# A change to a kernel

A Trainium2 kernel in raw Bass. Each change is traced through the code before it is run; then its result is given, and at the end why.

## The inputs

From the reference program:

~~~python
D_MODEL = 1024
BATCH = 1
SEQ = 256
DEPTH = 2
DEC_BATCH = 8
DEC_SEQ = 1
PAST_LEN = 2048
PAGE_SIZE = 128
N_A_LAYERS = DEPTH // 2
N_B_LAYERS = DEPTH - N_A_LAYERS
N_DENSE = (DEPTH + 1) // 2
N_MOE = DEPTH // 2
POOL_WINDOWS = (2, 4, 8, 16)
N_POOL_GROUPS = len(POOL_WINDOWS)
POOL_GROUP = D_MODEL // N_POOL_GROUPS
POOL_STATE = max(POOL_WINDOWS) - 1
ATTN_GROUPS = ((128, 1), (512, 4), (2048, 16))
N_ATTN_GROUPS = len(ATTN_GROUPS)
N_KV_HEADS = 16
HEAD_DIM = D_MODEL // N_KV_HEADS
N_Q_HEADS = N_ATTN_GROUPS * N_KV_HEADS
MAX_WINDOW = max(w for w, _ in ATTN_GROUPS)
BLK = 128
ROPE_THETA = 10000.0
D_FF = 2816
N_EXPERTS = 8
TOP_K = 2
D_FF_EXPERT = 3584
EPS = 1e-6
kernel_name = "yoco_pool_dilated_attn_step"
_drawn_inputs = setup_inputs
def setup_inputs(seed: int = 0) -> dict:
    key = jax.random.key(seed)
    ks = iter(jax.random.split(key, 48))
    D = D_MODEL
    def nrm(shape, scale=1.0):
        return scale * jax.random.normal(next(ks), shape, jnp.float32)
    def gain(shape):
        return 1.0 + 0.05 * nrm(shape)
    kv_buf = min(MAX_WINDOW, PAST_LEN)
    kv_width = N_KV_HEADS * HEAD_DIM
    return {
        "x_prompt": nrm((BATCH, SEQ, D)),
        "x_sample": nrm((DEC_BATCH, DEC_SEQ, D)),
        "state_pool": nrm((DEC_BATCH, N_A_LAYERS, POOL_STATE, D)),
        "cache_k": nrm((DEC_BATCH, kv_buf, N_KV_HEADS, HEAD_DIM)),
        "cache_v": nrm((DEC_BATCH, kv_buf, N_KV_HEADS, HEAD_DIM)),
        "c_prompt": nrm((BATCH, D)),
        "c_sample": nrm((DEC_BATCH, D)),
        "ada_mix_w": nrm((DEPTH, D, 3 * D), 0.5 * D ** -0.5),
        "ada_mix_b": nrm((DEPTH, 3 * D), 0.02),
        "g_pre_mix": gain((DEPTH, D)),
        "g_post_mix": gain((DEPTH, D)),
        "pool_w": nrm((N_A_LAYERS, N_POOL_GROUPS, POOL_GROUP, POOL_GROUP), POOL_GROUP ** -0.5),
        "pool_scale": 1.0 + 0.1 * nrm((N_A_LAYERS, D)),
        "g_kv": gain((D,)),
        "w_kv": nrm((D, 2 * kv_width), D ** -0.5),
        "w_q": nrm((N_B_LAYERS, D, N_Q_HEADS * HEAD_DIM), D ** -0.5),
        "w_o": nrm((N_B_LAYERS, kv_width, D), kv_width ** -0.5),
        "ada_ffn_w": nrm((DEPTH, D, 3 * D), 0.5 * D ** -0.5),
        "ada_ffn_b": nrm((DEPTH, 3 * D), 0.02),
        "g_pre_ffn": gain((DEPTH, D)),
        "g_post_ffn": gain((DEPTH, D)),
        "ffn_w1": nrm((N_DENSE, D, D_FF), D ** -0.5),
        "ffn_w3": nrm((N_DENSE, D, D_FF), D ** -0.5),
        "ffn_w2": nrm((N_DENSE, D_FF, D), D_FF ** -0.5),
        "router_w": nrm((N_MOE, D, N_EXPERTS), D ** -0.5),
        "router_b": nrm((N_MOE, N_EXPERTS), 0.01),
        "moe_w1": nrm((N_MOE, N_EXPERTS, D, D_FF_EXPERT), D ** -0.5),
        "moe_w3": nrm((N_MOE, N_EXPERTS, D, D_FF_EXPERT), D ** -0.5),
        "moe_w2": nrm((N_MOE, N_EXPERTS, D_FF_EXPERT, D), D_FF_EXPERT ** -0.5),
    }
def setup_inputs(seed=0):
    import zlib
    import numpy as np
    out = dict(_drawn_inputs(seed))
    spreads = {}
    factors = {'router_b': 3.006}
    for name, (base, spread) in spreads.items():
        noise = np.random.default_rng([zlib.crc32(name.encode()), seed]).standard_normal(out[name].shape)
        drawn = base * np.exp(spread * noise) if base else spread * noise
        out[name] = __import__('jax').numpy.asarray(drawn.astype(out[name].dtype))
    for name, factor in factors.items():
        out[name] = (out[name] * factor).astype(out[name].dtype)
    return out
~~~

## The kernel

This version passes the check below. Parts that the changes do not touch are left out, as marked.

~~~python
from contextlib import ExitStack
import concourse.bass as bass
from concourse import mybir
F32 = mybir.dt.float32
F32R = mybir.dt.float32r
I32 = mybir.dt.int32
ALU = mybir.AluOpType
ACT = mybir.ActivationFunctionType
X = mybir.AxisListType.X
P = 128
D = 1024
KC = D // P
T = 256
# ... lines 14 to 19 stand in the diff
H, HD = 16, 64
WIN = (2, 4, 8, 16)
STATE = 15
FF = 2816
FB = FF // P
NE = 8
# ... lines 26 to 37 left out
def _lay():
    at = 0
    for name, n in (("cos", NT), ("sin", NT), ("mask", NG * 256), ("cnt", 4 * 16), ("ident", P), ("rot", P),
                    ("before", P), ("ones", P), ("iota", SLOTS * PASSES), ("tri", NE * NE), ("eps", 1), ("slot", 4), ("head", H)):
# ... lines 42 to 52 left out
def slab_plan():
    plan = []
    ada = [[("ada", s, r, 4, c, 512) for c in range(0, 3 * D, 512) for r in (0, 4)] for s in range(4)]
    plan += ada[0] + ada[1]
    for c in range(0, FF, 256):
        plan += [("w1", 0, 0, KC, c, 256), ("w3", 0, 0, KC, c, 256)]
    for c in range(0, D, 256):
        plan += [("w2", 0, r, min(8, FB - r), c, 256) for r in range(0, FB, 8)]
    plan += ada[2]
    lin = [("wq", 0, 0, KC, c, 256) for c in range(0, NG * D, 256)]
    lin += [("wkv", 0, 0, KC, c, 256) for c in range(0, 2 * D, 256)]
    plan += lin[0:PAIRS]
    for c in range(LIN):
        plan += lin[c + PAIRS:c + PAIRS + 1]
        plan += [("ck", t, 0, 2, 0, D) for t in range(0, NB * NG, 2) if tile_at(t) // 2 == c]
    plan += [("cv", t, 0, 2, 0, D) for t in range(0, NB * NG, 2)]
    plan += [("wo", 0, 0, KC, c, 256) for c in range(0, D, 256)]
    plan += ada[3]
    return plan
def yoco_step(nc, w, o):
    plan = slab_plan()
    first = {}
    for n, item in enumerate(plan):
# ... lines 76 to 78 left out
    split = [n for n, item in enumerate(plan) if item[0] not in ("ck", "cv", "ada")]
    order = {n: i for i, n in enumerate(split)}
    firsts = {}
    for i, n in enumerate(split):
        firsts.setdefault(plan[n][:2], i)
    NSPLIT = len(split)
    ada_order = {n: i for i, n in enumerate(n for n, item in enumerate(plan) if item[0] == "ada")}
# ... lines 86 to 92 left out
    with ExitStack() as ctx:
# ... lines 94 to 104 left out
        def sem(name):
            return ctx.enter_context(nc.semaphore(name))
        wide = [ctx.enter_context(nc.psum_tensor(f"wide{i}", [P, 1024], F32)) for i in range(4)]
        bank = [wide[i // 2][:, 512 * (i % 2):512 * (i % 2 + 1)] for i in range(8)]
# ... lines 109 to 117 left out
        cos, sin, ident, rot, before, ones, iota = (cst(n) for n in ("cos", "sin", "ident", "rot", "before", "ones", "iota"))
        one1 = ones[:, 0:1]
        eps1 = cst("eps")
# ... lines 121 to 123 left out
        xT = sb("xT", [P, KC, NT])
        hT = sb("hT", [P, KC, NT])
        mT = sb("mT", [P, KC, NT])
        tT = sb("tT", [P, KC, NT])
        ada = sb("ada", [P, 4, 24, 1 + NB])
# ... lines 129 to 134 left out
        tHi = over("tHi", "tT", 0, [P, KC, NT], F32R)
        mLo = over("mLo", "mT", 0, [P, KC, NT], F32R)
        hLo = over("hLo", "hT", 0, [P, KC, NT], F32R)
        shared = sb("shared", [P, 4 * NT])
        arow = shared[:, 0:1024].rearrange("p (a n) -> p a n", a=2)
# ... lines 140 to 145 stand in the diff
        flag = sb("flag", [P, 1], I32)
        PHASE = 12840
        phase = sb("phase", [P, PHASE])
        def at(offset, *shape):
            n = 1
# ... lines 151 to 161 left out
        EXT = STATE + T
        xtok = at(0, 3, D)
        crow = at(3072, D)
        strow = at(4096, D)
# ... lines 166 to 174 left out
        pstate = at(0, D)
# ... lines 176 to 179 left out
        BLK = QEND + 2 * D
        kT = at(0, KC, NT)
        qT = at(KC * NT, NG * KC, NT)
        vtok = at(QEND, 2, D)
        ktok = at(QEND, 2, D)
        k_prod = [at(QEND + D * i, D) for i in range(2)]
        q_hi = over("q_hi", "phase", BLK, [P, D], F32R)
        rawT = at(BLK + D, 4, NT)
        rot_a = at(BLK + D + 4 * NT, NT)
        s_soft = at(BLK + D, 387)
        sm = [at(BLK + 1152 * i, NG, 384) for i in range(2)]
        woT = at(0, KC, NT)
        hflat = hT[:, :, :].rearrange("p a b -> p (a b)")
        tflat = tT[:, :, :].rearrange("p a b -> p (a b)")
        mflat = mT[:, :, :].rearrange("p a b -> p (a b)")
        vraw = hT
        q_lo = over("q_lo", "shared", 0, [P, D], F32R)
# ... lines 197 to 201 left out
        k_own = [std[:, 0:P], std[:, P:2 * P], rstd[:, 0:P]]
        s_stat = rstd[:, P:P + 4]
        pnewb = rstd[:, P + 4:2 * P + 4]
        new_rows = mflat[0:64, 0:D]
        sv_own = mflat[:, 1056:1056 + D]
# ... lines 207 to 209 left out
        htok = at(0, 3, D)
        x2tok = at(3072, 3, D)
        gtok = at(6144, 2, D)
        xe_hi = over("xe_hi", "phase", 8192, [P, KC, SLOTS], F32R)
        xe_lo = over("xe_lo", "phase", 9216, [P, KC, SLOTS], F32R)
        xg = hflat[:, 0:D]
        ye = mflat[:, 0:D]
        gsel = mflat[0:1 + NB, D:D + P]
        grow = at(10240, D)[0:1 + NB, :]
        upT_hi = [over(f"upT_hi{i}", "tT", 1024 * i, [P, 4, P], F32R) for i in range(2)]
        upT_lo = [over(f"upT_lo{i}", "tT", 1024 * i + 512, [P, 4, P], F32R) for i in range(2)]
# ... lines 221 to 237 left out
        back = ring[:, 0:3, :].rearrange("p a (b n) -> p (a b) n", n=D)
        fout = ring[:, 3:6, 0:D]
        x_rows = [nc.dram_tensor(f"x_rows{i}", (n, D), F32).ap() for i, n in enumerate(ROWS)]
        y_rows = [nc.dram_tensor(f"y_rows{i}", (n, D), F32).ap() for i, n in enumerate(ROWS)]
# ... lines 242 to 250 left out
            "in_const", "in_vec", "in_x", "in_state", "in_pool", "in_router"))
        act_step, dve_step, pool_step = sem("act_step"), sem("dve_step"), sem("pool_step")
        vec_turned, vec_read = sem("vec_turned"), sem("vec_read")
        c_silu, c_turned, c_read = sem("c_silu"), sem("c_turned"), sem("c_read")
        x_turned, x_taken = sem("x_turned"), sem("x_taken")
# ... lines 256 to 261 stand in the diff
        fup_silu, fup_done = sem("fup_silu"), sem("fup_done")
        fdn_taken = sem("fdn_taken")
        lin_raw, rot_summed, rot_done = sem("lin_raw"), sem("rot_summed"), sem("rot_done")
        kv_turned, kv_taken = sem("kv_turned"), sem("kv_taken")
        pair_ready = sem("pair_ready")
        qr_turned, qr_hi, qr_taken, picked, q_spread, k_used, k_halved, k_summed, s_turned = (sem(n) for n in (
# ... lines 268 to 292 left out
        def slab_source(item):
            name, k, r, nr, c, ncol = item
            a = {"ada": lambda: (w["ada_mix_w"], w["ada_ffn_w"])[k % 2][k // 2], "w1": lambda: w["ffn_w1"][0],
# ... lines 296 to 308 left out
        def expert_source(e, m, j, half):
            if m == 2:
                rows = slice(512 * j + 256 * half, 512 * j + 256 * (half + 1))
# ... lines 312 to 328 left out
        def _(sp):
# ... lines 330 to 335 left out
            for i, name in enumerate(("g_pre_mix", "g_post_mix", "g_pre_ffn", "g_post_ffn")):
# ... lines 337 to 342 left out
            def slab_free(m):
# ... lines 344 to 347 left out
                elif item_is(m, "ada"):
# ... lines 349 to 351 left out
            for n, item in enumerate(plan):
# ... lines 353 to 367 left out
            def experts(e, c, first=False):
                for k, (m, j, half) in enumerate(eslabs):
# ... lines 370 to 385 left out
            for q, n in enumerate((P, P, NB)):
# ... lines 387 to 391 left out
        def _(pe):
# ... lines 393 to 400 left out
            pe.transpose(bank[0][:, 0:96], vrow1[:, :], ident[0:96, 0:96])
            pe.transpose(bank[0][:, 96:176], vrow2[:, :], ident[0:80, 0:80]).then_inc(vec_turned, 1)
            pe.wait_ge(c_silu, 1)
            for k in range(KC):
                mm = pe.transpose(bank[1][:, 9 * k:9 * k + 9], crow[0:9, P * k:P * (k + 1)], ident[0:9, 0:9])
            mm.then_inc(c_turned, 1)
            pe.wait_ge(in_x, 32)
            for k in range(KC):
# ... lines 409 to 411 left out
                for c, n in ((0, P), (1, P), (2, NB)):
                    mm = pe.transpose(b[:, c * P:c * P + n], xtok[0:n, c, P * k:P * (k + 1)], ident[0:n, 0:n])
                mm.then_inc(x_turned, 1)
            pe.wait_ge(in_state, 16)
            for k in range(KC):
                if k >= 2:
                    pe.wait_ge(st_taken, k - 1)
                pe.transpose(bank[4 + k % 2][:, 0:120], strow[0:120, P * k:P * (k + 1)], ident[0:120, 0:120])\
# ... lines 420 to 428 left out
            def ada_product(s, j):
# ... lines 430 to 432 left out
                for half in range(2):
                    n = first[("ada", s)] + 2 * j + half
# ... lines 435 to 437 left out
                                       start=(half == 0), stop=(half == 1))
                    mm.then_inc(ada_used, 1)
                if j >= 1:
                    ada_columns(s, j - 1)
            def norm_sum(i):
# ... lines 443 to 450 stand in the diff
                for i in range(KC):
                    g, m = i // 2, i % 2
                    if i >= 2:
                        pe.wait_ge(pool_taken, i - 1)
                    for k in range(2):
                        mm = pe.matmul(bank[i % 2][:, 0:NT], poolw[:, g, k, P * m:P * (m + 1)], tT[:, 2 * g + k, :],
                                       start=(k == 0), stop=(k == 1))
                    mm.then_inc(pool_summed, 1)
                for k in range(KC):
                    mm = pe.transpose(bank[4 + k // 4][0:STATE + NB, P * (k % 4):P * (k % 4 + 1)], hT[:, k, T - STATE:NT], ident)
                mm.then_inc(ps_turned, 1)
# ... lines 462 to 529 left out
            def query_rows(g):
# ... lines 531 to 533 left out
                for j in range(KC):
                    mm = pe.matmul(bank[6 + j // 4][32 * g:32 * (g + 1), P * (j % 4):P * (j % 4 + 1)], qT[:, g * KC + j, NT - 32:NT], ident,
                                   start=True, stop=True)
                mm.then_inc(qr_turned, 1)
            def spread(t):
                g = t // NB
                rows = slice(32 * g, 32 * (g + 1))
# ... lines 541 to 565 left out
            def sample_weights():
# ... lines 567 to 571 left out
                pe.matmul(bank[5][:, 0:P], pnewb, ident, start=True, stop=True).then_inc(pn_spread, 1)
# ... lines 573 to 733 left out
            for q in range(2):
                cols = slice(512 * q, 512 * (q + 1))
                pe.matmul(bank[4 + q][:, :], gsel[:, :], grow[:, cols], start=True, stop=True)
                mm = pe.matmul(bank[6 + q][0:NB, :], ident[0:1 + NB, 1:1 + NB], grow[:, cols], start=True, stop=True)
# ... lines 738 to 740 left out
            def turn_rows(e, c, ahead):
# ... lines 742 to 744 left out
                for k in range(KC):
                    mm = pe.transpose(bank[k // 4][:, P * (k % 4):P * (k % 4 + 1)], xg[:, P * k:P * (k + 1)], ident)
                    if k % 4 == 3:
                        mm.then_inc(xe_turned, 1)
            def expert(e, c, last):
# ... lines 750 to 762 left out
                def turn(j):
                    pe.wait_ge(up_ready, count(FCH, j + 2))
                    pe.wait_ge(upT_ready, count(FCH, j + 1))
                    for i in range(4):
                        mm = pe.transpose(bank[5][:, SLOTS * i:SLOTS * (i + 1)], up[0:SLOTS, P * i:P * (i + 1)], ident[0:SLOTS, 0:SLOTS])
                    mm.then_inc(up_turned, 1)
                def down(j, between=None):
# ... lines 770 to 773 left out
                    for half in range(2):
                        hi, lo = weights(2, j, half, 2)
                        for i in range(2):
                            for q in range(2):
                                cols = slice(512 * q, 512 * (q + 1))
# ... lines 779 to 807 left out
        def _(act):
            steps = [0]
            def link(ins):
                steps[0] += 1
                ins.then_inc(act_step, 1)
                act.wait_ge(act_step, steps[0])
# ... lines 814 to 830 left out
            act.wait_ge(in_vec, 16 * 10)
            act.activation(crow[0:9, :], crow[0:9, :], ACT.Silu).then_inc(c_silu, 1)
            act.wait_ge(in_const, 32)
            act.activation(ident_r[:, :], ident, ACT.Copy)
            def norm(i, src):
                for hf, ks in enumerate(HALVES):
# ... lines 837 to 843 stand in the diff
                    act.activation(mT[:, i, :], bank[i % 2][:, 0:NT], ACT.Copy, scale=vec2[:, 72 + i:73 + i]).then_inc(pool_taken, 1)
            def pool_state_out():
                act.wait_ge(ps_turned, 1)
                for k in range(2):
                    ins = act.activation(pstate[0:STATE + NB, 512 * k:512 * (k + 1)], bank[4 + k][0:STATE + NB, :], ACT.Copy)
                ins.then_inc(ps_rows, 1)
# ... lines 850 to 852 left out
            for j in range(6):
                ada_rows(0, j)
                if j == 0:
                    norm(0, xT)
            for j in range(6):
                ada_rows(1, j)
                if j == 2:
                    pool_out()
                    norm(1, mT)
                    pool_state_out()
                if j == 4:
                    norm(2, xT)
            highs(firsts[("w1", 0)] + PAIRS)
            act.wait_ge(out_done, 32)
            def operand_high(n, out, src):
                for hf, ks in enumerate(HALVES):
                    act.wait_ge(h_ready, 2 * n - 1 + hf)
                    act.activation(out[:, ks, :], src[:, ks, :], ACT.Copy).then_inc(act_hi, 1)
            operand_high(1, tHi, hT)
# ... lines 872 to 890 left out
            for j in range(6):
                ada_rows(2, j)
                if j == 0:
                    norm(3, mT)
                if j == 2:
                    norm(4, xT)
            i_lin, i_wo = firsts[("wq", 0)], firsts[("wo", 0)]
            highs(i_lin + 1)
            operand_high(2, tHi, hT)
            highs(i_lin + PAIRS)
            def query_high(g):
                rows = slice(32 * g, 32 * (g + 1))
# ... lines 903 to 906 left out
            def pick(t):
                rows = slice(32 * (t // NB), 32 * (t // NB + 1))
# ... lines 909 to 911 left out
                act.activation(q_pick[rows, t % 2, :], ident[rows, col:col + 1].to_broadcast([32, P]), ACT.Copy).then_inc(picked, 1)
# ... lines 913 to 917 left out
            for c in range(LIN):
                act.wait_ge(pair_used, i_lin + c + 1)
                for m in range(2):
                    src = bank[2 * (c % 2) + m][:, 0:NT]
                    r = 2 * c + m
                    if c >= LIN - 4:
                        act.activation(vraw[:, r - 2 * (LIN - 4), :], src, ACT.Copy).then_inc(lin_raw, 1)
# ... lines 925 to 927 left out
                    act.activation(rawT[:, r % 4, :], src, ACT.Copy, scale=(SCALE if c < 4 * NG else 1.0)).then_inc(lin_raw, 1)
                if c == 4 * NG - 1:
                    operand_high(3, tHi, hT)
# ... lines 931 to 937 left out
                if c == LIN - 2:
# ... lines 939 to 941 left out
                    act.activation(s_soft, s_soft, ACT.Exp, bias=s_stat[:, 0:1], accum_out=s_stat[:, 1:2]).then_inc(s_exp, 1)
# ... lines 943 to 962 left out
            def whole_exp(p, n):
# ... lines 964 to 966 left out
                act.activation(sm[n][:, :, 0:T], wide[n][:, 0:768].rearrange("p (g k) -> p g k", g=NG), ACT.Exp,
                               bias=p_stat[:, p % 2, 0, 2 * n:2 * n + 1], accum_out=p_stat[:, p % 2, 1, 2 * n:2 * n + 1]).then_inc(a_exp, 1)
            def early_exp(p, n):
# ... lines 970 to 972 left out
                act.activation(sm[n][:, :, T:T + P], bank[4 + n][:, 0:384].rearrange("p (g k) -> p g k", g=NG), ACT.Exp,
                               bias=p_stat[:, p % 2, 0, 2 * n + 1:2 * n + 2], accum_out=p_stat[:, p % 2, 1, 2 * n + 1:2 * n + 2]).then_inc(a_exp, 1)
# ... lines 975 to 979 left out
            for p in range(KC + 2):
# ... lines 981 to 983 left out
                if p == 1:
                    act.wait_ge(sv_summed, 1)
                    act.wait_ge(n_rows, 32)
                    act.activation(hLo[:, :, T:NT], small[:, :, :], ACT.Copy).then_inc(sv_hi, 1)
# ... lines 988 to 994 left out
                if p >= 2:
                    act.wait_ge(a_out, p - 1)
                    act.activation(hLo[:, p - 2, 0:T], bank[7][:, 0:T], ACT.Copy).then_inc(a_hi, 1)
# ... lines 998 to 1001 left out
            for c in range(4):
                highs(i0 + c + PAIRS)
                act.wait_ge(pair_used, i0 + c + 1)
                for m in range(2):
                    act.activation(woT[:, 2 * c + m, :], bank[((2, 3), (4, 5))[c % 2][m]][:, 0:NT], ACT.Copy).then_inc(wo_taken, 1)
# ... lines 1007 to 1038 left out
            def expert(e, c, last):
# ... lines 1040 to 1044 left out
                for k, (m, j, half) in enumerate(eslabs):
# ... lines 1046 to 1073 left out
            for q, n in enumerate((P, P, NB)):
                act.wait_ge(f_ready, q + 1)
                act.activation(back[0:n, q, :], fout[0:n, q, :], ACT.Square, accum_out=tail_s[0:n, q, 0:1]).then_inc(act_step, 1)
            for q, n in enumerate((P, P, NB)):
                act.wait_ge(act_step, steps[0] + q + 1)
                act.activation(tail_s[0:n, q, 1:2], tail_s[0:n, q, 0:1], ACT.Sqrt, bias=eps1[0:n], scale=1.0 / D).then_inc(f_std, 1)
        @block.vector
        def _(dve):
            steps = [0]
            def link(ins):
                steps[0] += 1
                ins.then_inc(dve_step, 1)
                dve.wait_ge(dve_step, steps[0])
# ... lines 1087 to 1092 left out
            dve.tensor_reduce(fold[:, :], ident.rearrange("p (a b) -> p b a", a=4)[:, 0:9, :], X, ALU.add).then_inc(fold_ready, 1)
            dve.tensor_reduce(cst("head"), ident.rearrange("p (a r) -> p r a", a=8), X, ALU.add)
            for f in range(2):
                dve.tensor_reduce(slot8[:, 4 * f:4 * (f + 1)], ident.rearrange("p (i f r) -> p f i r", f=2, r=16)[:, f], X, ALU.add)
# ... lines 1097 to 1101 left out
            for k in range(KC):
                dve.wait_ge(x_turned, k + 1)
                dve.tensor_copy(xT[:, k, :], bank[2 + k % 2][:, 0:NT]).then_inc(x_taken, 1)
            dve.wait_ge(x_taken, KC)
            dve.sem_inc(norm_in, 2)
# ... lines 1107 to 1111 left out
            def across(a, n):
                return a.unsqueeze(2).to_broadcast(list(a.shape[:2]) + [n])
            def ada_take(s, kind, layer):
                a = ada[:, s]
# ... lines 1116 to 1118 left out
                sums = bank[6][:, 0:216].rearrange("p (m n) -> p m n", m=24)
                link(dve.tensor_tensor(a, sums, across(vec1[:, col:col + 24], 9), ALU.add))
                pre, post = 32 * kind + 8 * layer, 32 * kind + 16 + 8 * layer
                dve.scalar_tensor_tensor(a[:, 8:16, :], a[:, 8:16, :], 1.0, across(vec2[:, pre:pre + 8], 9), ALU.add, ALU.mult)
                link(dve.tensor_tensor(a[:, 16:24, :], a[:, 16:24, :], across(vec2[:, post:post + 8], 9), ALU.mult))
                dve.sem_inc(ada_taken, 1)
# ... lines 1125 to 1134 stand in the diff
                src = tT if src is None else src
                for k in range(ks.start, ks.stop):
                    dve.tensor_scalar(out[:, k, 0:T], src[:, k, 0:T], ada[:, s, 8 + k, 0:1], ada[:, s, k, 0:1], ALU.mult, ALU.add)
                link(dve.tensor_tensor(small[:, ks, :], src[:, ks, T:NT], vec(s, 1, ks)[:, :, 1:9], ALU.mult))
# ... lines 1139 to 1149 stand in the diff
            for ks in HALVES:
                normalise(xT, ks)
            ada_take(0, 0, 0)
            for ks in HALVES:
                modulate(0, hT, ks, None)
            link(dve.tensor_copy(ext[:, :, STATE:EXT], hT[:, :, 0:T]))
            link(dve.tensor_copy(sExt[:, :, :, STATE], hT[:, :, T:NT]))
            link(dve.tensor_tensor(sum_a[:, :, 1:EXT], ext[:, :, 1:EXT], ext[:, :, 0:EXT - 1], ALU.add))
            link(dve.tensor_tensor(sum_b[:, 2:KC, 3:EXT], sum_a[:, 2:KC, 3:EXT], sum_a[:, 2:KC, 1:EXT - 2], ALU.add))
            link(dve.tensor_tensor(sum_a[:, 4:KC, 7:EXT], sum_b[:, 4:KC, 7:EXT], sum_b[:, 4:KC, 3:EXT - 4], ALU.add))
            link(dve.tensor_tensor(sum_b[:, 6:KC, 15:EXT], sum_a[:, 6:KC, 15:EXT], sum_a[:, 6:KC, 7:EXT - 8], ALU.add))
            for g, n in enumerate(WIN):
                s = (sum_a, sum_b)[g % 2]
                ks = slice(2 * g, 2 * g + 2)
                link(dve.scalar_tensor_tensor(tT[:, ks, 16:T], s[:, ks, STATE + 16:EXT], 1.0 / n, ext[:, ks, STATE + 16:EXT],
                                              ALU.mult, ALU.subtract))
                link(dve.tensor_tensor(tT[:, ks, 0:16], s[:, ks, STATE:STATE + 16],
                                       invcnt[:, g, :].unsqueeze(1).to_broadcast([P, 2, 16]), ALU.mult))
                link(dve.tensor_tensor(tT[:, ks, 0:16], tT[:, ks, 0:16], ext[:, ks, STATE:STATE + 16], ALU.subtract))
                for k in range(2 * g, 2 * g + 2):
                    link(dve.tensor_reduce(small[:, k, :], sExt[:, k, :, STATE + 1 - n:STATE + 1], X, ALU.add))
                    link(dve.scalar_tensor_tensor(tT[:, k, T:NT], small[:, k, :], 1.0 / n, sExt[:, k, :, STATE], ALU.mult, ALU.subtract))
            dve.sem_inc(pm_ready, 1)
# ... lines 1173 to 1184 stand in the diff
            for ks in HALVES:
                modulate(1, hT, ks, h_ready)
            lows_to(firsts[("w1", 0)] + PAIRS)
            def operand_low(n, out, src, hi):
                for hf, ks in enumerate(HALVES):
                    dve.wait_ge(act_hi, 2 * n - 1 + hf)
                    dve.tensor_tensor(out[:, ks, :], src[:, ks, :], hi[:, ks, :].bitcast(F32), ALU.subtract).then_inc(act_lo, 1)
            dve.wait_ge(out_done, 32)
            operand_low(1, mLo, hT, tHi)
# ... lines 1194 to 1198 left out
            for c in range(FB // 2):
# ... lines 1200 to 1202 left out
                for m in range(2):
# ... lines 1204 to 1207 left out
                    dve.tensor_tensor(g_new[:, i % 4, :], bank[4 * (c % 2) + 2 + m][:, 0:NT], silu_up[:, i % 2, :], ALU.mult).then_inc(fup_done, 1)
# ... lines 1209 to 1212 left out
            for c in range(4):
                lows_to(min(i0 + 3 * c + 3 + PAIRS, firsts[("wq", 0)]))
                dve.wait_ge(pair_used, i0 + 3 * c + 3)
                for m in range(2):
                    dve.tensor_copy(mT[:, 2 * c + m, :], bank[((0, 1), (4, 5))[c % 2][m]][:, 0:NT]).then_inc(fdn_taken, 1)
# ... lines 1218 to 1231 stand in the diff
            lows_to(i_lin + 1)
            operand_low(2, mLo, hT, tHi)
            def rope(r):
                out = qT[:, r, :] if r < NG * KC else kT[:, r - NG * KC, :]
                dve.wait_ge(rot_summed, r + 1)
                link(dve.tensor_tensor(rot_a, bank[4 + r % 2][:, 0:NT], sin, ALU.mult))
                dve.wait_ge(cos_done, r + 1)
                dve.tensor_tensor(out, out, rot_a, ALU.add).then_inc(rot_done, 1)
                dve.wait_ge(rot_done, r + 1)
            def query_low(g):
                rows = slice(32 * g, 32 * (g + 1))
                dve.wait_ge(qr_hi, g + 1)
                for q in range(2):
                    cols = slice(512 * q, 512 * (q + 1))
                    ins = dve.tensor_tensor(q_lo[rows, cols], bank[6 + q][rows, :], q_hi[rows, cols].bitcast(F32), ALU.subtract)
                ins.then_inc(qr_taken, 1)
            def key_sums(t):
                dve.wait_ge(k_halved, t + 1)
                dve.tensor_reduce(s_scores[:, t // NB, H * (t % NB):H * (t % NB + 1)],
                                  k_prod[t % 2].rearrange("p (h d) -> p h d", d=HD)[:, :, 0:HD // 2], X, ALU.add).then_inc(k_summed, 1)
            def key_products(t):
# ... lines 1253 to 1257 left out
                for q in range(2):
                    cols = slice(512 * q, 512 * (q + 1))
                    ins = dve.tensor_tensor(k_prod[t % 2][:, cols], slab_view(n)[:, t % 2, cols], bank[6 + q], ALU.mult)
                ins.then_inc(k_used, 1)
                if t >= 1:
                    key_sums(t - 1)
            def key_input():
                dve.wait_ge(act_lo, 4)
                for ks in HALVES:
                    link(dve.tensor_tensor(hT[:, ks, :], xT[:, ks, :], wide4(rstd[:, :]), ALU.mult))
                    for k in range(ks.start, ks.stop):
                        ins = dve.tensor_scalar(hT[:, k, :], hT[:, k, :], vec2[:, 64 + k:65 + k], None, ALU.mult)
                    link(ins)
                    dve.sem_inc(h_ready, 1)
            def own_keys():
                for a in (std, rstd):
                    ins = dve.memset(a[:, :], 0.0)
                link(ins)
                for g in range(NG):
                    for n in range(2):
                        q = slice(HD * n, HD * (n + 1))
                        ins = dve.tensor_tensor(k_own[g].rearrange("p (b j s) -> p b j s", b=NB, j=KC)[q, :, :, n],
                                                qT[q, g * KC:(g + 1) * KC, T:NT].rearrange("p j b -> p b j"),
                                                kT[q, :, T:NT].rearrange("p j b -> p b j"), ALU.mult)
                link(ins)
                dve.sem_inc(pair_ready, 1)
            def sample_softmax():
# ... lines 1285 to 1289 left out
                link(dve.reciprocal(s_stat[:, 2:3], s_stat[:, 1:2]))
                dve.tensor_scalar(s_soft, s_soft, s_stat[:, 2:3], None, ALU.mult).then_inc(s_prob, 1)
                dve.wait_ge(s_prob, 1)
                link(dve.tensor_reduce(s_stat[:, 3:4], s_soft[:, 384:387], X, ALU.add))
                dve.tensor_copy(pnewb, s_stat[:, 3:4].to_broadcast([P, P])).then_inc(pn_ready, 1)
            for c in range(LIN):
                if c == 1:
                    key_input()
                if c == 4 * NG:
                    operand_low(3, mLo, hT, tHi)
# ... lines 1300 to 1318 left out
            for f in range(2):
                half = slice(4 * f, 4 * (f + 1))
# ... lines 1321 to 1324 left out
            for n in range(2):
                q = slice(HD * n, HD * (n + 1))
                pn = bank[5][q, 0:P].rearrange("p (b j s) -> p j b s", b=NB, j=KC)[:, :, :, n]
                ins = dve.tensor_tensor(small[q, :, :], pn, vraw[q, :, T:NT], ALU.mult)
# ... lines 1329 to 1338 left out
            def weight(p, n):
                dve.wait_ge(a_sum, 2 * p + n + 1)
                link(dve.reciprocal(p_stat[:, p % 2, 2, 2 * n:2 * n + 2], p_stat[:, p % 2, 1, 2 * n:2 * n + 2]))
                dve.tensor_scalar(p_sum[n][:, 0:T], p_sum[n][:, 0:T], p_stat[:, p % 2, 2, 2 * n:2 * n + 1], None, ALU.mult)
                dve.tensor_scalar(p_sum[n][:, T:T + P], p_sum[n][:, T:T + P], p_stat[:, p % 2, 2, 2 * n + 1:2 * n + 2], None, ALU.mult).then_inc(a_norm, 1)
            for p in range(KC + 2):
# ... lines 1345 to 1348 left out
                if p == 1:
                    dve.wait_ge(sv_turned, 1)
                    dve.tensor_tensor(small[:, :, :], small[:, :, :], bank[6][:, 0:NB * KC].rearrange("p (k b) -> p k b", k=KC), ALU.add)\
# ... lines 1352 to 1358 left out
                if p == 0:
                    dve.wait_ge(cache_used, NB * NG // 2)
                    for q in range(2):
                        ins = dve.tensor_tensor(sv_own[:, 512 * q:512 * (q + 1)].rearrange("p (h d) -> p h d", d=HD),
                                                bank[6 + q].rearrange("p (h d) -> p h d", d=HD),
                                                cst("head")[:, 8 * q:8 * (q + 1)].unsqueeze(2).to_broadcast([P, 8, HD]), ALU.mult)
                    ins.then_inc(sv_picked, 1)
                if p == 1:
                    dve.wait_ge(sv_hi, 1)
                    dve.tensor_tensor(mLo[:, :, T:NT], small[:, :, :], hLo[:, :, T:NT].bitcast(F32), ALU.subtract).then_inc(sv_done, 1)
                if 1 <= p <= KC:
                    weight(p - 1, 1)
                if p >= 2:
                    dve.wait_ge(a_hi, p - 1)
                    dve.tensor_tensor(mLo[:, p - 2, 0:T], bank[7][:, 0:T], hLo[:, p - 2, 0:T].bitcast(F32), ALU.subtract).then_inc(a_taken, 1)
                if 5 <= p < KC:
                    lows_to(i_wo + p - 4)
            lows_to(NSPLIT)
# ... lines 1377 to 1386 stand in the diff
            ada_take(3, 1, 1)
            for ks in HALVES:
                modulate(3, hT, ks, h_ready)
            dve.memset(lg, 0.0)
            dve.memset(r_c, 0.0)
            dve.tensor_copy(gsel[:, :], ident[0:1 + NB, 0:1].to_broadcast([1 + NB, P]))
            link(dve.tensor_scalar(rowbase, iota[:, 0:NE], float(SLOTS), None, ALU.mult))
# ... lines 1394 to 1399 left out
            mine, other = lg.unsqueeze(3).to_broadcast(cube), lg.unsqueeze(2).to_broadcast(cube)
            dve.tensor_tensor(r_a, other, mine, ALU.is_gt)
            link(dve.tensor_tensor(r_b, other, mine, ALU.is_equal))
            link(dve.tensor_tensor(r_b, r_b, tri.unsqueeze(1).to_broadcast(cube), ALU.mult))
            link(dve.tensor_tensor(r_a, r_a, r_b, ALU.add))
            link(dve.tensor_reduce(rank, r_a, X, ALU.add))
# ... lines 1406 to 1411 left out
            dve.tensor_tensor(r_a[:, 0:2, 0, :], bank[1][:, 0:2 * NE].rearrange("p (q e) -> p q e", q=2), rowbase.unsqueeze(1).to_broadcast([P, 2, NE]), ALU.add)
            link(dve.tensor_tensor(r_a[0:NB, 2, 0, :], bank[1][0:NB, 2 * NE:3 * NE], rowbase[0:NB, :], ALU.add))
            dve.tensor_copy(r_a[:, 0:2, 1, :], bank[1][:, 0:2 * NE].rearrange("p (q e) -> p q e", q=2))
            link(dve.tensor_copy(r_a[0:NB, 2, 1, :], bank[1][0:NB, 2 * NE:3 * NE]))
            for c in range(1, PASSES):
                ins = dve.tensor_scalar(r_a[:, :, 1 + c, :], r_a[:, :, 1, :], SLOTS * c - 0.5, float((NE - 1) * SLOTS), ALU.is_gt, ALU.mult)
            link(ins)
            for c in range(1, PASSES):
                link(dve.tensor_tensor(r_a[:, :, 0, :], r_a[:, :, 0, :], r_a[:, :, 1 + c, :], ALU.add))
            for i in range(2):
                ins = dve.tensor_tensor(r_b[:, :, i, :], r_a[:, :, 0, :], picks[:, i], ALU.mult)
            link(ins)
            for i in range(2):
                ins = dve.tensor_reduce(rowsum[:, i, :], r_b[:, :, i, :], X, ALU.add)
            link(ins)
            dve.tensor_copy(row[:, 0], rowsum).then_inc(row_ready, 1)
            link(dve.tensor_scalar(r_d, rowsum, ROWS[0] - 0.5, 4.0 * (ROWS[0] + ROWS[1]), ALU.is_lt, ALU.mult))
            link(dve.tensor_tensor(r_d, r_d, rowsum, ALU.add))
            dve.tensor_scalar(row[:, 1], r_d, -float(ROWS[0]), None, ALU.add).then_inc(row_ready, 1)
            dve.wait_ge(lg_exp, 1)
            link(dve.tensor_tensor(r_c, r_c, sel, ALU.mult))
            link(dve.tensor_reduce(r_s[:, :, 1:2], r_c, X, ALU.add))
            link(dve.reciprocal(r_s[:, :, 2:3], r_s[:, :, 1:2]))
            link(dve.tensor_tensor(gate, r_c, r_s[:, :, 2:3].to_broadcast([P, 3, NE]), ALU.mult))
            for i in range(2):
                ins = dve.tensor_tensor(r_b[:, :, i, :], gate, picks[:, i], ALU.mult)
            link(ins)
            for i in range(2):
                ins = dve.tensor_reduce(gpair[:, i, :], r_b[:, :, i, :], X, ALU.add)
# ... lines 1441 to 1449 left out
            for q in range(2):
                cols = slice(512 * q, 512 * (q + 1))
# ... lines 1452 to 1468 left out
            def expert(e, c, last):
# ... lines 1470 to 1475 left out
                for k, (m, j, half) in enumerate(eslabs):
                    if (m, half) == (3, 1):
                        dve.wait_ge(pair_used, used_by(e, c, 3, j))
                        dve.wait_ge(silu_done, count(FCH, j + 2))
                        dve.tensor_tensor(up[0:SLOTS, :], bank[4][0:SLOTS, :], up_s[0:SLOTS, :], ALU.mult).then_inc(up_ready, 1)
# ... lines 1481 to 1509 left out
            for q, n in tiles:
# ... lines 1511 to 1513 left out
                dve.tensor_tensor(fout[0:n, q, :], fout[0:n, q, :], x2tok[0:n, q, :], ALU.add).then_inc(y_done, 1)
        @block.gpsimd
        def _(pool):
            pool.dma_start(o["pool_sample"][:, 0, 0:STATE - 1, :], w["state_pool"][:, 0, 1:STATE, :]).then_inc(moved_up, 16)
            pool.wait_ge(moved_up, 16)
            def turned_half(r):
                out = qT[:, r, :] if r < NG * KC else kT[:, r - NG * KC, :]
                pool.wait_ge(lin_raw, r + 1)
                pool.tensor_tensor(out, rawT[:, r % 4, :], cos, ALU.mult).then_inc(cos_done, 1)
            def halve(t):
                pool.wait_ge(k_used, t + 1)
                x = k_prod[t % 2].rearrange("p (h d) -> p h d", d=HD)
                pool.tensor_tensor(x[:, :, 0:HD // 2], x[:, :, 0:HD // 2], x[:, :, HD // 2:HD], ALU.add).then_inc(k_halved, 1)
# ... lines 1527 to 1532 left out
            for p in range(KC):
                for n in range(2):
# ... lines 1535 to 1537 left out
                    pool.tensor_tensor(p_sum[n], sm[n][:, 0, :], sm[n][:, 1, :], ALU.add).then_inc(pool_step, 1)
                    pool.wait_ge(pool_step, 2 * p + n + 1)
                    pool.tensor_tensor(p_sum[n], p_sum[n], sm[n][:, 2, :], ALU.add).then_inc(a_sum, 1)
# ... lines 1541 to 1555 left out
            def collect(over, done):
                for q, n in enumerate(rows):
                    for i in range(2):
                        pool.indirect_dma_start(back[0:n, 3 * i + q, :], None, y_rows[over][:, :],
                                                bass.IndirectOffsetOnAxis(ap=row[0:n, over, i, q:q + 1], axis=0),
                                                bounds_check=ROWS[over] - 1, oob_is_err=False).then_inc(done[q], 16)
# ... lines 1562 to 1570 left out
            def experts(c):
                for e in range(NE):
                    done = c * NE + e
                    if e == 0:
                        if c:
                            pool.wait_ge(xe_turned, 2 * done)
                        rows_in(0, c)
                    if e + 1 < NE:
                        pool.wait_ge(xe_turned, 2 * (done + 1))
                        rows_in(e + 1, c)
                    pool.wait_ge(y0_copied, done + 2)
                    pool.wait_ge(y1_copied, done + 2)
                    pool.dma_start(slab_rows(y_rows, e, c), ye[:, :]).then_inc(y_stored, 16)
                    pool.wait_ge(y_stored, 16 * (done + 1))
# ... lines 1585 to 1653 left out
~~~

## The check

Each version is built for the chip and then run in the instruction-level simulator with its race detector on. The run must end, and the outputs must be finite and agree with the reference within bounds. A version can fail by a data race, a semaphore race, a deadlock, NaN or inf, wrong values, a read of memory that it has not written, or a refusal by the build. The simulator fills memory that was never written with NaN and refuses most reads of bytes that still belong to an earlier tile.

## Change 1, to the kernel above

~~~diff
--- before.py
+++ after.py
@@ -14,6 +14,7 @@
 NB = 8
 HALVES = (slice(0, KC // 2), slice(KC // 2, KC))
 NT = T + NB
+NQ = NT // 4
 PAST = 2048
 GROUPS = ((128, 1), (512, 4), (2048, 16))
 NG = len(GROUPS)
@@ -140,6 +141,8 @@
         g_new = shared[:, :].rearrange("p (a n) -> p a n", a=4)
         std = sb("std", [P, NT])
         rstd = sb("rstd", [P, NT])
+        std4, inv4 = std[:, 0:NQ], std[:, NQ:2 * NQ]
+        spread_rstd = bank[0][:, 0:NT]
         small = sb("small", [P, KC, NB])
         rw = sb("rw", [P, KC, NE])
         rb = sb("rb", [1, NE])
@@ -256,6 +259,7 @@
         st_turned, st_taken = sem("st_turned"), sem("st_taken")
         ada_taken = sem("ada_taken")
         norm_in, sq_ready, norm_summed, std_ready = sem("norm_in"), sem("sq_ready"), sem("norm_summed"), sem("std_ready")
+        norm_root, norm_spread = sem("norm_root"), sem("norm_spread")
         h_ready = sem("h_ready")
         pm_ready, pool_summed, pool_taken = sem("pm_ready"), sem("pool_summed"), sem("pool_taken")
         ps_turned = sem("ps_turned")
@@ -443,8 +447,15 @@
                 for k in range(KC):
                     if k % (KC // 2) == 0:
                         pe.wait_ge(sq_ready, 2 * i + 2 * k // KC + 1)
-                    mm = pe.matmul(bank[7][:, 0:NT], ones, tT[:, k, :], start=(k == 0), stop=(k == KC - 1))
+                    for j in range(4):
+                        mm = pe.matmul(bank[7][32 * j:32 * (j + 1), 0:NQ], ones[:, 0:32], tT[:, k, NQ * j:NQ * (j + 1)],
+                                       start=(k == 0), stop=(k == KC - 1))
                 mm.then_inc(norm_summed, 1)
+                pe.wait_ge(std_ready, i + 1)
+                for j in range(4):
+                    mm = pe.matmul(bank[0][:, NQ * j:NQ * (j + 1)], ident[:, 32 * j:32 * j + 1].to_broadcast([P, P]), inv4,
+                                   start=True, stop=True)
+                mm.then_inc(norm_spread, 1)
             def pool_mixer():
                 pe.wait_ge(in_pool, 16)
                 pe.wait_ge(pm_ready, 1)
@@ -837,7 +848,7 @@
                     act.wait_ge(norm_in, 2 * i + hf + 1)
                     act.activation(tT[:, ks, :], src[:, ks, :], ACT.Square).then_inc(sq_ready, 1)
                 act.wait_ge(norm_summed, i + 1)
-                act.activation(std[:, :], bank[7][:, 0:NT], ACT.Sqrt, bias=eps1, scale=1.0 / D).then_inc(std_ready, 1)
+                act.activation(std4, bank[7][:, 0:NQ], ACT.Sqrt, bias=eps1, scale=1.0 / D).then_inc(norm_root, 1)
             def pool_out():
                 for i in range(KC):
                     act.wait_ge(pool_summed, i + 1)
@@ -1125,10 +1136,11 @@
             def wide4(a, n=KC // 2):
                 return a.unsqueeze(1).to_broadcast([P, n, a.shape[-1]])
             def inverse(i):
-                dve.wait_ge(std_ready, i + 1)
-                link(dve.reciprocal(rstd[:, :], std[:, :]))
+                dve.wait_ge(norm_root, i + 1)
+                dve.reciprocal(inv4, std4).then_inc(std_ready, 1)
+                dve.wait_ge(norm_spread, i + 1)
             def normalise(src, ks):
-                link(dve.tensor_tensor(tT[:, ks, :], src[:, ks, :], wide4(rstd[:, :]), ALU.mult))
+                link(dve.tensor_tensor(tT[:, ks, :], src[:, ks, :], wide4(spread_rstd), ALU.mult))
             def vec(s, first, ks):
                 return ada[:, s, 8 * first + ks.start:8 * first + ks.stop]
             def modulate(s, out, ks, done, src=None):
@@ -1139,11 +1151,13 @@
                 link(dve.tensor_tensor(out[:, ks, T:NT], small[:, ks, :], vec(s, 0, ks)[:, :, 1:9], ALU.add))
                 if done is not None:
                     dve.sem_inc(done, 1)
-            def residual(s, ks, done):
-                for k in range(ks.start, ks.stop):
-                    dve.scalar_tensor_tensor(xT[:, k, 0:T], tT[:, k, 0:T], ada[:, s, 16 + k, 0:1], xT[:, k, 0:T], ALU.mult, ALU.add)
-                link(dve.tensor_tensor(small[:, ks, :], tT[:, ks, T:NT], vec(s, 2, ks)[:, :, 1:9], ALU.mult))
-                link(dve.tensor_tensor(xT[:, ks, T:NT], xT[:, ks, T:NT], small[:, ks, :], ALU.add))
+            def gated(s, src):
+                for k in range(KC):
+                    dve.tensor_scalar(hT[:, k, 0:T], src[:, k, 0:T], ada[:, s, 16 + k, 0:1], None, ALU.mult)
+                link(dve.tensor_tensor(hT[:, :, T:NT], src[:, :, T:NT], vec(s, 2, slice(0, KC))[:, :, 1:9], ALU.mult))
+            def residual(ks, done):
+                normalise(hT, ks)
+                link(dve.tensor_tensor(xT[:, ks, :], xT[:, ks, :], tT[:, ks, :], ALU.add))
                 if done is not None:
                     dve.sem_inc(done, 1)
             inverse(0)
@@ -1173,12 +1187,12 @@
             for hf in range(2):
                 dve.wait_ge(pool_taken, KC // 2 * (hf + 1))
                 dve.sem_inc(norm_in, 1)
+            dve.wait_ge(ps_turned, 1)
+            gated(0, mT)
             inverse(1)
             for ks in HALVES:
-                normalise(mT, ks)
-                residual(0, ks, norm_in)
+                residual(ks, norm_in)
             inverse(2)
-            dve.wait_ge(ps_turned, 1)
             for ks in HALVES:
                 normalise(xT, ks)
             ada_take(1, 1, 0)
@@ -1218,14 +1232,15 @@
             for hf in range(2):
                 dve.wait_ge(fdn_taken, KC // 2 * (hf + 1))
                 dve.sem_inc(norm_in, 1)
+            gated(1, mT)
             inverse(3)
-            for hf, ks in enumerate(HALVES):
-                normalise(mT, ks)
-                residual(1, ks, norm_in)
+            for ks in HALVES:
+                residual(ks, norm_in)
             i_lin, i_wo = firsts[("wq", 0)], firsts[("wo", 0)]
             inverse(4)
             for ks in HALVES:
                 normalise(xT, ks)
+            dve.tensor_copy(rstd[:, :], spread_rstd)
             ada_take(2, 0, 1)
             for ks in HALVES:
                 modulate(2, hT, ks, h_ready)
@@ -1377,10 +1392,10 @@
             for hf in range(2):
                 dve.wait_ge(wo_taken, KC // 2 * (hf + 1))
                 dve.sem_inc(norm_in, 1)
+            gated(2, woT)
             inverse(5)
-            for hf, ks in enumerate(HALVES):
-                normalise(woT, ks)
-                residual(2, ks, norm_in)
+            for ks in HALVES:
+                residual(ks, norm_in)
             inverse(6)
             for ks in HALVES:
                 normalise(xT, ks)
~~~

### Trace

1. The diff, hunk by hunk.
- Constants: `NQ = NT // 4`, with NT = 256 + 8 = 264, so NQ = 66.
- Buffers: `std4` = `std[:, 0:66]`, `inv4` = `std[:, 66:132]`, `spread_rstd` = `bank[0][:, 0:264]`.
- Semaphores: `norm_root`, `norm_spread` are new.
- PE `norm_sum`: four column-tile sums into `bank[7][32j:32j+32, 0:66]`, a wait on `std_ready`, four matmuls into `bank[0]`, increment of `norm_spread`.
- ACT `norm`: Sqrt reads `bank[7][:, 0:66]`, writes `std4`, increments `norm_root`.
- DVE `inverse`: writes `inv4`, increments `std_ready`, waits on `norm_spread`. `normalise` reads `bank[0]`.
- DVE `gated` writes `hT`; `residual` is rewritten.
- Layer 0 mixer: `ps_turned` wait moves up, `gated(0, mT)` added.
- After the FFN: `gated(1, mT)`, and an unlinked `tensor_copy(rstd, spread_rstd)`.
- After `wo`: `gated(2, woT)`.

2. Sum groups. For each k, j = 0..3 writes partitions 0-31, 32-63, 64-95, 96-127 of bank 7, columns 0:66, from tokens 0:66, 66:132, 132:198, 198:264. Does `start` of j = 1 clear the bits of j = 0? The Trainium skill, "PSUM — Partial Sum Buffer", states that a first matmul clears the bank only on the quadrants it writes, and that groups in different quadrants are independent. Each j has its own quadrant, starting at 0/32/64/96, and all 128 partitions get written before the Sqrt, which still waits on `norm_summed`. The sums hold.

3. Spread matmuls. lhsT[p, m] = ident[p, 32j], so out[m, 66j + n] = inv4[32j, n], the inverse for token 66j + n. All four use `start=True, stop=True` on disjoint columns; clearing bits leaves data, and nothing accumulates. 264 fp32 fit one bank of 512. The stationary operand has a step of 0 along the free dimension; whether a matmul accepts that, the Trainium skill does not say, so a build refusal is neither shown nor excluded.

4. Semaphore counts. For i = 0: ACT raises `norm_root` to 1, DVE's reciprocal raises `std_ready` to 1, PE raises `norm_spread` to 1. For i = 3 the values are 4, for i = 6 they are 7. Each has one incrementing engine. `std4` and `inv4` are disjoint. Sqrt i + 1 follows `norm_summed` i + 2, which PE issues after its wait on `std_ready` i + 1, so the rewrite of `std4` follows the reciprocal. No ambiguity arises.

5. Deadlock? PE now blocks inside `norm_sum(i)` until DVE reaches `inverse(i)`. For i = 1 DVE first waits on `ps_turned` = 1, raised at the end of `pool_mixer`. ACT's `norm(1, mT)` needs `norm_in` 3 and 4, after `pool_taken` 4 and 8, so PE's sum 1 follows the pool matmuls, and the transposes sit in the same function. That increment is issued before PE blocks. PE's call sites (lines 462-529, 573-733) are left out. No cycle is visible.

6. Bank 0, earlier users. `pool_out` reads `bank[0]`; DVE sees `pool_taken` 8 before `norm_in` 4, which leads to spread 1. The FFN-down copies into `mT` read bank 0 on DVE, closed by `fdn_taken` 8 before `norm_in` 8. Spread i + 1 against `normalise` reads of spread i: `residual` links both instructions before `sem_inc(norm_in)`, and spread i + 1 follows `sq_ready`. These orders are complete.

7. Bank 0, later writers. After `inverse(0)` DVE reads bank 0 in two linked `normalise` calls; the pool matmul into `bank[0]` waits `pm_ready`, raised after them. After `inverse(2)` the FFN products depend on `h_ready` through `act_hi`/`act_lo`, raised in `modulate` after the links. `ada_product` runs on PE meanwhile; the bank it writes (lines 420-437) is left out.

8. The added `dve.tensor_copy(rstd[:, :], spread_rstd)` has no increment. Its neighbours: linked `normalise` before, and `ada_take` after, whose `link(dve.tensor_tensor(a, sums, ...))` increments on a later instruction of the same FIFO queue and is waited on. `key_input` reads `rstd` and PE's c = 0 product rewrites `bank[0]` only after that link and `h_ready`. `rstd` is written before its first read. The order rests on the later link.

9. Values. `residual` computes (src × gate) × rstd + x, the old product reordered. `tT` is rewritten by `normalise` after `norm_spread`, which follows PE's reads of `tT`. The difference is rounding only.

10. `gated` overwrites `hT`; who still reads it? For s = 0 the transposes of `hT[:, k, 241:264]`, closed by the moved `dve.wait_ge(ps_turned, 1)`. For s = 1, `operand_high(1)` and `operand_low(1)` precede the FFN products and `fdn_taken` 8. For s = 2, `hLo` over `hT` feeds the `wo` products; `wo_taken` 8 follows `pair_used` i0 + 4. All three are ordered.

11. `gated(0, mT)` reads `ada[:, 0, 16:24]`, written in `ada_take(0)`; `gated(1)` and `gated(2)` likewise follow `ada_take(1)` and `ada_take(2)`. `mT` is covered by `pool_taken` 8 and `fdn_taken` 8, `woT` by `wo_taken` 8. ACT's Square reads `mT` concurrently, read against read in SBUF. The eight `tensor_scalar` writes go to columns 0:256 and the linked one to 256:264, disjoint; the link follows them all before `normalise(hT, ks)` reads.

12. Removed waits. The old `link` on the reciprocal is replaced by `std_ready` and `norm_spread`. `inv4` is rewritten by reciprocal i + 1 after DVE saw `norm_spread` i + 1. Other waiters on `std_ready` may stand in left-out lines; its increment now comes after the Sqrt, later than before, with equal counts. `k_own` over `std` and `rstd`: `own_keys` memsets come after `key_input`, later than norm 4; norm 5 comes after attention.

13. Bank sharing at `inverse(6)` and bank collisions. DVE reads bank 0 while ACT touches bank 7 or banks 4-5 in printed lines. In the printed lines PE next uses bank 0 after norm 6 in `turn_rows`, behind routing, which depends on `h_ready`; any earlier transposes into `htok` or `x2tok` and their banks (lines 573-733) are left out. Transposes of `xT` for `x2tok` could start without `h_ready`; the printed lines do not decide it. At i = 0, the reads of `bank[0][:, 0:176]` (`vec_read`) stand in lines 1087-1092, also left out.

14. Weighing. No fault follows from printed lines. Open items, ranked: a bank 0 overlap with unseen PE writes (step 7, 13), the zero-step stationary operand (step 3), the unlinked copy (step 8). The riskiest new access is the `normalise` read of `bank[0]`, opened by `dve.wait_ge(norm_spread, i + 1)` and closed by `link` before `norm_in`, `pm_ready` or `h_ready`. The forecast is a pass, with a race on bank 0 as the likeliest alternative.

Verdict before the run: it passes the check (chance of passing: 66 in 100).

### Result

The version passed the check. It also gave the right result on a Trainium2 chip.

## Why change 1 passed

A near version failed with a data race:

~~~text
PsumBankConflict: PSUM bank conflict (core 0): PE WRITE(wide3) and the earlier DVE READ(wide3) both use PSUM bank 7, partitions 0-31, and nothing orders them: the earlier instruction is DVE instruction #90 and engine PE is only synchronized with DVE instructions through #89.
Prior Instruction I-12237 : DVE TensorTensor out=[dt.float32@tT_56_set+1056:[[2112, 128], [1, 1056]]] in=[dt.float32@hT_54_set+1056:[[2112, 128], [1, 1056]], dt.float32@wide3_set+640:[[1024, 128], [0, 4], [1, 264]]] op=AluOpType.mult  update:S[dve_step]++1
[cut]
~~~

From that version to this one:

~~~diff
--- before.py
+++ after.py
@@ -143,5 +143,5 @@
         rstd = sb("rstd", [P, NT])
         std4, inv4 = std[:, 0:NQ], std[:, NQ:2 * NQ]
-        spread_rstd = bank[7][:, P:P + NT]
+        spread_rstd = bank[0][:, 0:NT]
         small = sb("small", [P, KC, NB])
         rw = sb("rw", [P, KC, NE])
@@ -454,5 +454,5 @@
                 pe.wait_ge(std_ready, i + 1)
                 for j in range(4):
-                    mm = pe.matmul(bank[7][:, P + NQ * j:P + NQ * (j + 1)], ident[:, 32 * j:32 * j + 1].to_broadcast([P, P]), inv4,
+                    mm = pe.matmul(bank[0][:, NQ * j:NQ * (j + 1)], ident[:, 32 * j:32 * j + 1].to_broadcast([P, P]), inv4,
                                    start=True, stop=True)
                 mm.then_inc(norm_spread, 1)
@@ -1141,5 +1141,5 @@
                 dve.wait_ge(norm_spread, i + 1)
             def normalise(src, ks):
-                link(dve.tensor_tensor(tT[:, ks, :], src[:, ks, :], wide4(spread_rstd[:, :]), ALU.mult))
+                link(dve.tensor_tensor(tT[:, ks, :], src[:, ks, :], wide4(spread_rstd), ALU.mult))
             def vec(s, first, ks):
                 return ada[:, s, 8 * first + ks.start:8 * first + ks.stop]
@@ -1241,4 +1241,5 @@
             for ks in HALVES:
                 normalise(xT, ks)
+            dve.tensor_copy(rstd[:, :], spread_rstd)
             ada_take(2, 0, 1)
             for ks in HALVES:
@@ -1279,5 +1280,5 @@
                 dve.wait_ge(act_lo, 4)
                 for ks in HALVES:
-                    link(dve.tensor_tensor(hT[:, ks, :], xT[:, ks, :], wide4(spread_rstd[:, :]), ALU.mult))
+                    link(dve.tensor_tensor(hT[:, ks, :], xT[:, ks, :], wide4(rstd[:, :]), ALU.mult))
                     for k in range(ks.start, ks.stop):
                         ins = dve.tensor_scalar(hT[:, k, :], hT[:, k, :], vec2[:, 64 + k:65 + k], None, ALU.mult)
~~~

The weakest place is the second half of `residual`. `residual(ks, norm_in)` raises `norm_in` after the first half. ACT then squares that half, and PE, released by `sq_ready`, starts the next sums into `bank[7][32 * j:32 * (j + 1), 0:NQ]` while DVE may still run `normalise(hT, ks)` for the second half. `spread_rstd = bank[0][:, 0:NT]` keeps that DVE read out of bank 7. Bank 0 is rewritten by the spread matmuls only after `std_ready`, which follows both halves.

The near version had `spread_rstd = bank[7][:, P:P + NT]`. Its message names a DVE read at `wide3_set+640` (512 + 128, bank 7 column 128) with `hT` at +1056 (4 × 264, the second half), unordered against a PE write to bank 7, partitions 0-31. The PE instruction is cut; it is likely the j = 0 sum. Columns 0:66 and 128:392 are disjoint. The Trainium skill, "PSUM — Partial Sum Buffer", states the deciding rule: two engines in one bank and quadrant collide even at different addresses, and colliding reads mostly get wrong data. The message agrees. The near version on a chip: not run.

The trace in hindsight. The forecast was right. Step 6 decided it: the next spread into bank 0 follows the second `sq_ready`, hence both linked halves of `residual`. The trace never set PE's early sums into bank 7 against DVE's second-half `normalise`, which is why the bank choice matters. Steps 5, 7, 12 and 13 rested on left-out lines (PE's call sites, the `ada_product` bank, other `std_ready` waiters, `vec_read`). The run settles these for the check: no cycle and no bank 0 race. The zero-step stationary operand of step 3 built and gave the right result on a chip. The unlinked copy of step 8 raised no race.

To carry over. When a change moves a value that DVE reads over several instructions into PSUM, check every PE write to that bank and quadrant that a half-way increment releases; disjoint columns do not separate them.
